# A change to a kernel

A Trainium2 kernel in raw Bass. Each change is traced through the code before it is run; then its result is given, and at the end why.

## The inputs

From the reference program:

~~~python
D_MODEL = 1024
BATCH = 1
SEQ = 512
DEPTH = 2
GRID_W = 64
CTX_LEN = 256
EPS = 1e-6
ADA_CHUNKS = 6
MLA_HEADS = 4
MLA_NOPE = 64
MLA_ROPE = 32
MLA_QK = MLA_NOPE + MLA_ROPE
MLA_V = 64
MLA_Q_LORA = 192
MLA_KV_LORA = 128
ROPE_THETA = 10000.0
Q_BLOCK = 128
GDN_HEADS = 4
GDN_DK = 128
GDN_DV = 128
GDN_CONV = 3
GDN_CHUNK = 64
POOL_WINDOWS = (2, 4, 8, 16)
POOL_GROUP = 64
POOL_WIDTH = POOL_GROUP * len(POOL_WINDOWS)
D_MIX = MLA_HEADS * MLA_V + GDN_HEADS * GDN_DV + POOL_WIDTH
N_EXPERTS = 16
EC_CAPACITY_FACTOR = 2
D_EXPERT = 512
IN_SPLITS = (MLA_Q_LORA, MLA_KV_LORA, MLA_ROPE,
             GDN_HEADS * GDN_DK, GDN_HEADS * GDN_DK, GDN_HEADS * GDN_DV, GDN_HEADS * GDN_DV,
             2 * GDN_HEADS, 2 * GDN_HEADS, POOL_WIDTH)
IN_COLS = sum(IN_SPLITS)
kernel_name = "hybrid_mla_gdn_pool_ecmoe_dit"
~~~

The reference program's inputs, by name, type and shape:

~~~text
x: float32 [1, 512, 1024]
c: float32 [1, 1024]
ctx: float32 [1, 256, 1024]
c_ctx: float32 [1024]
ada_w: float32 [2, 1024, 6144]
ada_b: float32 [2, 6144]
norm1_g: float32 [2, 1024]
norm2_g: float32 [2, 1024]
w_in: float32 [2, 1024, 2672]
mla_q_a_norm: float32 [2, 192]
mla_w_uq: float32 [2, 192, 384]
mla_kv_a_norm: float32 [2, 128]
mla_w_ukv: float32 [2, 128, 512]
mla_q_norm: float32 [2, 96]
mla_k_norm: float32 [2, 96]
gdn_conv_w: float32 [2, 3, 1536]
gdn_a_log: float32 [2, 2, 4]
gdn_dt_bias: float32 [2, 2, 4]
gdn_norm_g: float32 [2, 128]
pool_w: float32 [2, 4, 64, 64]
pool_scale: float32 [2, 256]
w_out: float32 [2, 1024, 1024]
moe_router: float32 [2, 1024, 16]
moe_w_gate: float32 [2, 16, 1024, 512]
moe_w_up: float32 [2, 16, 1024, 512]
moe_w_down: float32 [2, 16, 512, 1024]
~~~

## The kernel

This version passes the check below. Parts that the changes do not touch are left out, as marked.

~~~python
from contextlib import ExitStack
import numpy as np
import concourse.bass as bass
from concourse import mybir
F32 = mybir.dt.float32
ALU = mybir.AluOpType
ACT = mybir.ActivationFunctionType
AX = mybir.AxisListType
P = 128
D = 1024
KD = D // P
CTX = 256
# ... lines 13 to 24 left out
GH = 4
# ... lines 26 to 36 left out
LEVELS = 7
HALF = P // 2
# ... lines 39 to 58 left out
SLOT_COLS = 256
# ... lines 60 to 64 left out
IN_LOADS = [("pool", OFF[9], OFF[10]), ("qlkv", 0, SLOT_COLS), ("kvr", SLOT_COLS, OFF[3])]
IN_LOADS += [("qkv%d" % j, OFF[3] + 256 * j, OFF[3] + 256 * (j + 1)) for j in range(6)]
IN_LOADS += [("z%d" % j, OFF[6] + 256 * j, OFF[6] + 256 * (j + 1)) for j in range(2)]
def shape_constants():
    s = np.arange(P)
    out = {"k_ident": np.eye(P, dtype=np.float32)}
    out["k_tri"] = np.stack([s[:, None] <= s[None, :], s[:, None] >= s[None, :]], 1).astype(np.float32)
    lev = np.zeros((P, 2, LEVELS, HALF), np.float32)
    half = HALF * (s // HALF)[:, None] + np.arange(HALF)[None, :]
    for n in range(LEVELS - 1):
        b = 1 << n
        same = (s[:, None] // (2 * b)) == (half // (2 * b))
        low_row, low_col = (s[:, None] // b) % 2 == 0, (half // b) % 2 == 0
        lev[:, 0, n] = same & ~low_row & low_col
        lev[:, 1, n] = same & low_row & ~low_col
    lev[:, :, LEVELS - 1] = (s[:, None] == half)[:, None, :]
    out["k_lev"] = lev
# ... lines 82 to 103 left out
def build_program(nc, A, out):
    ctx = ExitStack()
    with ctx:
# ... lines 107 to 112 left out
        ring = sb("ring", [P, SLOTS, KD * SLOT_COLS])
        big = sb("big", [P, 12 * T])
        sz = sb("sz", [P, 4 * T])
        dT = sb("dT", [P, 2, T])
# ... lines 117 to 120 left out
        lev = sb("lev", [P, 2, LEVELS, HALF])
        wbuf = sb("wbuf", [P, 2 * GH * HALF])
# ... lines 123 to 140 left out
        psum = ctx.enter_context(nc.psum_tensor("psum", [P, BANKS, 512], F32))
# ... lines 142 to 144 left out
        def at(t, first, shape):
            n = int(np.prod(shape))
            v = t[:, first:first + n]
            if len(shape) == 2:
                return v.rearrange("p (a b) -> p a b", a=shape[0])
            if len(shape) == 3:
                return v.rearrange("p (a b c) -> p a b c", a=shape[0], b=shape[1])
            if len(shape) == 4:
                return v.rearrange("p (a b c d) -> p a b c d", a=shape[0], b=shape[1], c=shape[2])
            return v
# ... lines 155 to 169 left out
        rtrow = dT[0:N_EXP, :, :].rearrange("p c t -> p (c t)")[:, 2 * SLOT_COLS:2 * SLOT_COLS + T]
# ... lines 171 to 189 left out
        gEB = [at(arena, (10 + d) * G1, (GH, P)) for d in range(2)]
        gV = [at(arena, (12 + d) * G1, (GH, P)) for d in range(2)]
        gK = [at(arena, (14 + d) * G1, (GH, P)) for d in range(2)]
        gKD = [at(arena, (16 + d) * G1, (GH, P)) for d in range(2)]
        lent = ring[:, LENT:SLOTS, :].rearrange("p s c -> p (s c)")
        gX = at(lent, 0, (2, GH, P))
# ... lines 196 to 201 stand in the diff
        gZ = at(wbuf, 0, (GH, HALF))
        eye = lev[:, 0, LEVELS - 1, :]
        szT = at(sz, 0, (4, T))
        arow = dT[:, :, :].rearrange("p c t -> p (c t)")[:, 0:2 * SLOT_COLS].rearrange("p (a c) -> p a c", a=2)
        hrow = at(big, 0, (NT, D))
        n_slot = KD * SLOT_COLS
# ... lines 208 to 210 left out
        places = [at(big, NT * D, (KD, SLOT_COLS)), xT[:, :, 0:CTX], at(sz, 0, (2, D)), at(arena, 7 * T, (2, D)),
                  at(big, CT * D, (2, D)), at(big, CT * D + n_slot, (2, D))]
        assert CTX == SLOT_COLS and NT * D + n_slot <= 12 * T
# ... lines 214 to 217 left out
        tkw = dT[0:CTX_ROW + N_EXP, :, :].rearrange("p c t -> p (c t)")[:, 2 * SLOT_COLS:2 * SLOT_COLS + SEQ]
# ... lines 219 to 291 left out
        def product_ready(eng, key, i=None):
            b, n, per = where[key]
            eng.wait_ge(bank_full[b], plus(n + 1, per, i))
            return psum[:, b, :]
        def read_out(ins, key):
            ins.then_inc(bank_free[where[key][0]], 1)
        def evacuated(eng, key, i=None):
            b, n, per = where[key]
            eng.wait_ge(bank_free[b], plus(n + 1, per, i))
# ... lines 301 to 342 left out
        def _(pe):
            held = []
            def claim(key):
                while turn[0] % BANKS in held:
                    turn[0] += 1
                b = turn[0] % BANKS
                turn[0] += 1
                if uses[b]:
                    pe.wait_ge(bank_free[b], uses[b])
                where[key] = (b, uses[b], 0)
                uses[b] += 1
                return psum[:, b, :]
            def done(ins, key):
                ins.then_inc(bank_full[where[key][0]], 1)
# ... lines 357 to 369 left out
            def stay_warm(n):
# ... lines 371 to 376 left out
                for _ in range(n):
                    pe.matmul(psum[:, b, :], lhsT=lev[:, 0, 0:2, :], rhs=lev[:, 0:2, 0:4, :], start=True, stop=True)
            def sum_over_partitions(l, which, sqs, sqd):
# ... lines 380 to 382 left out
                lat = claim(("ss", l, which, 1))
                need = which == 1 or l == 0
                con = claim(("ss", l, which, 0)) if need else None
                pe.wait_ge(s[sqd], KD)
                done(pe.matmul(lat, lhsT=ones[:, :], rhs=sqsum[:, CTX:T], start=True, stop=True), ("ss", l, which, 1))
                if need:
                    done(pe.matmul(con[:, 0:CTX], lhsT=ones[:, :], rhs=sqsum[:, 0:CTX], start=True, stop=True),
# ... lines 390 to 392 left out
            def ada_columns(a, o):
                evacuated(pe, ("ar", a))
                for j in range(SLOT_COLS // P):
# ... lines 396 to 399 left out
            def ada_load(half):
                a = ada[0]
                key = ("ar", a)
                if half == 0:
                    ada[1] = claim(key)
                    held.append(where[key][0])
                    ada[2] = weights(("ada", a, None))
                for k in range(half * KD // 2, (half + 1) * KD // 2):
                    r = 32 * (k % 4)
                    m = pe.matmul(ada[1][r:r + 32, 0:SLOT_COLS], lhsT=scol[:, 2 * k:2 * k + 32], rhs=ada[2][:, k, :],
                                  start=half == 0, stop=half == 1)
                if half == 1:
                    if not ada_starts(a):
                        m = ada_columns(a - 1, ada[1][:, SLOT_COLS:])
                    done(m, key)
# ... lines 415 to 417 left out
            def ada_last(a):
                key = ("am", a)
                b = claim(key)
                done(ada_columns(a, b), key)
            pe.wait_ge(s_ident, 16 * 3)
            b = claim("c")
            done(pe.transpose(b[:, 0:16], cstage, ident[0:16, 0:16]), "c")
# ... lines 425 to 427 left out
            for k in range(KD):
                for half, tiles in enumerate((range(0, 4), range(4, 6))):
                    key = ("x", k, half)
                    b = claim(key)
                    for j, i in enumerate(tiles):
                        m = pe.transpose(b[:, j * P:(j + 1) * P], xin[:, i, k * P:(k + 1) * P], ident[:, :])
                    done(m, key)
            for l in range(DEPTH):
# ... lines 436 to 440 left out
                b = claim(("cols", l))
                done(pe.transpose(b[:, 0:N_COLS], pstage[0:N_COLS, :], ident[0:N_COLS, 0:N_COLS]), ("cols", l))
# ... lines 443 to 466 left out
                def token_rows(key, src, ts, r=0):
                    n = src.shape[0]
                    b = claim(key)
                    for i in ts:
                        m = pe.transpose(b[:, i * n:(i + 1) * n], src[:, i * P:(i + 1) * P], ident[r:r + n, r:r + n])
                    done(m, key)
# ... lines 473 to 496 left out
                b = claim(("rs", l))
# ... lines 498 to 509 left out
                done(m, ("rs", l))
# ... lines 511 to 513 left out
                def project(n):
# ... lines 515 to 517 left out
                    b = claim(key)
# ... lines 519 to 523 left out
                    done(m, key)
                def turn_rows(n):
                    kind, i = jobs[n]
                    key = (kind + "t", l, i)
                    b = claim(key)
# ... lines 529 to 531 left out
                    done(m, key)
# ... lines 533 to 543 left out
                for m in range(8, 12):
                    qkv(m, qkv_segs(m))
                    if m >= 8:
                        for c in (2 * m - 16, 2 * m - 15):
                            pe.wait_ge(s["lsq"], c + 1)
                            for g in qkv_segs(c):
                                t0, n = SEGS[g]
                                key = ("ln", l, c, g)
                                b = claim(key)
                                done(pe.matmul(b[:, 0:n], lhsT=ones[:, :], rhs=l2b[:, c % 2, t0:t0 + n], start=True,
                                               stop=True), key)
                def gate_steps():
                    for m in range(4):
# ... lines 557 to 559 left out
                        bs = [(g, key, claim(key)) for g, key in bs]
                        held.extend(where[key][0] for _, key, _ in bs)
                        for k in range(KD):
                            for g, key, b in bs:
# ... lines 564 to 566 left out
                                if k == KD - 1:
                                    done(x, key)
# ... lines 569 to 575 left out
                def scores(i, h):
                    k0 = 0
                    for part, nk in enumerate(keys_of(i)):
                        key = ("s", l, i, h, part)
                        b = claim(key)
                        done(pe.matmul(b[:, 0:nk * P], lhsT=QT[0:QK, h, i * P:(i + 1) * P],
# ... lines 582 to 590 left out
                def weighted(n):
                    i, h = calls[n]
                    nk = sum(keys_of(i))
                    if h == 0:
                        claim(("o", l, i))
# ... lines 596 to 604 left out
                    else:
                        done(m, ("o", l, i))
                        held.remove(where[("o", l, i)][0])
                def turn_attention(n):
                    i, h = calls[n]
                    if h == H - 1:
                        key = ("at", l, i)
                        b = claim(key)
# ... lines 613 to 615 left out
                        done(m, key)
                scores(*calls[0])
                for n, (i, h) in enumerate(calls):
# ... lines 619 to 624 left out
                    for part, nk in enumerate(keys_of(i)):
                        key = ("pt", l, i, h, part)
                        b = claim(key)
# ... lines 628 to 630 left out
                        done(m, key)
# ... lines 632 to 638 left out
                for c in range(2):
                    for g in segs:
                        key = ("pm", l, c, g)
                        b = claim(key)
                        pe.wait_ge(s["pool"], c + 1)
                        t0, n = SEGS[g]
                        done(pe.matmul(b[:, 0:n], lhsT=poolw[:, c, :], rhs=dT[:, c, t0:t0 + n], start=True,
# ... lines 646 to 648 left out
                b = claim(("gc", l))
# ... lines 650 to 656 left out
                done(m, ("gc", l))
                pe.wait_ge(s["lmul"], 2 * GH)
                j_out = 0 if need_ctx else CT
                def heads(key, f, wait=None):
                    b = claim(key)
                    for h in range(GH):
                        m = f(b[:, h * P:(h + 1) * P], h)
                    done(m, key)
                def gdn_piece(what, j, d):
# ... lines 666 to 668 left out
                    if what == "g" and j == 0:
                        heads(("g", l, j, d), lambda o, h: pe.matmul(
                            o, lhsT=gb[:, 0, i, d * GH + h:d * GH + h + 1].to_broadcast([P, P]), rhs=tri[:, d, :],
# ... lines 672 to 683 left out
                    elif what == "wt":
# ... lines 685 to 687 left out
                        heads(("wt", l, j, d), lambda o, h: pe.matmul(
                            o, lhsT=gK[d][:, h, :], rhs=gX[:, d, h, :], start=True, stop=True))
                    elif what == "v":
# ... lines 691 to 694 left out
                        b = claim(("v", l, j, d))
                        for h in range(GH):
                            o = b[:, h * P:(h + 1) * P]
                            m = pe.matmul(o, lhsT=gX[:, d, h, :], rhs=gV[d][:, h, :], start=True, stop=j == 0)
                            if j:
                                m = pe.matmul(o, lhsT=gK[d][:, h, :], rhs=S[:, d, h, :], start=False, stop=True)
                        done(m, ("v", l, j, d))
                    elif what == "go" and use_o:
                        b = claim(("go", l, j, d))
# ... lines 704 to 712 left out
                        done(m, ("go", l, j, d))
                    elif what == "st" and j < NT - 1:
                        evacuated(pe, ("v", l, j, d))
                        heads(("st", l, j, d), lambda o, h: pe.matmul(
                            o, lhsT=gKD[d][:, h, :], rhs=gV[d][:, h, :], start=True, stop=True))
                def gdn_between(j, slot):
                    for what, i, d in between(j, slot):
                        gdn_piece(what, i, d)
                    if l == 0:
# ... lines 722 to 727 stand in the diff
                evacuated(pe, ("gc", l))
                b = claim(("gt", l))
                done(pe.transpose(b[0:2 * NT * GH, 0:P], gc.rearrange("p d i h -> p (d i h)"), ident[:, :]), ("gt", l))
                for j in range(NT):
                    x = gXC[j % 2]
                    pe.wait_ge(s["ml"], (LEVELS - 1) * j + 1)
                    for d in range(2):
# ... lines 735 to 742 stand in the diff
                    for n in range(1, LEVELS - 1):
                        pe.wait_ge(s["ml"], (LEVELS - 1) * j + n + 1)
                        for d in range(2):
                            key = ("z", l, j, d, n)
# ... lines 747 to 755 stand in the diff
                            pe.wait_ge(s["x0"], j + 1)
                        for d in range(2):
                            key = ("x", l, j, d, n)
                            b = claim(key)
                            evacuated(pe, ("z", l, j, d, n))
                            for h in range(GH):
# ... lines 762 to 769 stand in the diff
                    key = ("z6", l, j)
                    b = claim(key)
                    for d in range(2):
# ... lines 773 to 780 stand in the diff
                    b = claim(key)
                    evacuated(pe, ("z6", l, j))
                    for h in range(GH):
                        for d in range(2):
                            r = rows_of[d]
                            m = pe.matmul(b[r, h * HALF:(h + 1) * HALF], lhsT=x[r, d, 0, h, :], rhs=gZ[r, h, :],
                                          start=True, stop=True)
                    done(m, key)
                    gdn_between(j, 2 * LEVELS - 2)
                for what in ("wt", "v", "go"):
                    for d in range(2):
                        gdn_piece(what, NT - 1, d)
                def head_squares(h):
                    pe.wait_ge(s["osq"], h + 1)
                    for g in segs:
                        t0, n = SEGS[g]
                        key = ("on", l, h, g)
                        b = claim(key)
                        done(pe.matmul(b[:, 0:n], lhsT=ones[:, :], rhs=sqb[:, h % 2, t0:t0 + n], start=True,
                                       stop=True), key)
                out_w, out_b = {}, {}
                def out_part(n, ks):
                    if n // 2 not in out_w:
                        out_w[n // 2] = weights(("out", l, n // 2))
                    if n not in out_b:
                        out_b[n] = [(g, claim(("y", l, n, g))) for g in segs]
                        held.extend(where[("y", l, n, g)][0] for g in segs)
                    w, c = out_w[n // 2], n % 2 * P
                    for k in ks:
                        if k in OUT_GDN:
                            pe.wait_ge(s["mixd"], k - OUT_GDN[0] + 1)
                        for g, b in out_b[n]:
# ... lines 813 to 815 left out
                            if k == OUT_GDN[-1]:
                                done(m, ("y", l, n, g))
# ... lines 818 to 834 left out
                bs = [(g, claim(("rtT", l, g))) for g in segs]
                for k in range(KD):
                    pe.wait_ge(s["h2"], k + 1)
                    for g, b in bs:
# ... lines 839 to 841 left out
                        if k == KD - 1:
                            done(m, ("rtT", l, g))
# ... lines 844 to 846 left out
                def token_major(ts):
                    for i in ts:
                        for q in range(2):
                            key = ("hr", l, i, q)
                            b = claim(key)
# ... lines 852 to 854 left out
                            done(m, key)
                token_major((CT, CT + 1))
                pe.wait_ge(s["aff"], 1)
                for g in segs:
                    key = ("aT", l, g)
                    b = claim(key)
# ... lines 861 to 863 left out
                    done(m, key)
# ... lines 865 to 872 left out
                for g in reversed(segs):
                    key = ("tk", l, g)
                    b = claim(key)
# ... lines 876 to 878 left out
                    done(m, key)
# ... lines 880 to 1024 left out
                turn_tokens(lambda name: claim(("first", l, name)), lambda m, name: done(m, ("first", l, name)),
# ... lines 1026 to 1094 left out
        def _(sp):
# ... lines 1096 to 1112 left out
            def part_of_pair(n, l, first, part):
# ... lines 1114 to 1120 left out
                if part < SLOTS:
                    sp.dma_start(slot(n, KD // 2, 2 * SLOT_COLS), src).then_inc(slot_full[slot_of[n]], 16)
# ... lines 1123 to 1222 left out
        def _(act):
# ... lines 1224 to 1244 left out
            def ada_mods(a, b):
                return act.copy(modraw[:, 2 * a:2 * a + 2, :].rearrange("p m c -> p (m c)"), b[:, 0:4])
            def ada_out(a):
                key = ("ar", a)
                b = product_ready(act, key)
                m = act.copy(arow[:, a % 2, :], b[:, 0:SLOT_COLS])
                if not ada_starts(a):
                    m = ada_mods(a - 1, b[:, SLOT_COLS:])
# ... lines 1253 to 1270 left out
            def narrow(l, name, dst, gs):
                for g in gs:
# ... lines 1273 to 1275 left out
                    read_out(act.copy(dst[:, t0:t0 + n], b[0:dst.shape[0], 0:n]), key)
# ... lines 1277 to 1285 left out
            for k in range(KD):
                b = product_ready(act, ("x", k, 1))
                read_out(act.copy(xT[:, k, 512:T], b[:, 0:256]), ("x", k, 1))
# ... lines 1289 to 1294 left out
            for dst, name in ((tri[:, :, :], "k_tri"), (rope[:, :, :, :], "k_rope"),
                              (poolc[:, :, :], "k_pool"), (lev[:, :, :, :], "k_lev")):
                act.dma_start(dst, A[name]).then_inc(s_const, 16)
            for l in range(DEPTH):
# ... lines 1299 to 1312 left out
                for c in range(2):
                    for g in segs:
# ... lines 1315 to 1317 left out
                        read_out(act.copy(U[:, c, UO[g]:UO[g] + n], b[:, 0:n]), key)
# ... lines 1319 to 1328 left out
                for g in (0, 1):
                    t0, n = SEGS[g]
                    b = product_ready(act, ("in", l, "kvr", g))
                    act.copy(kabrow[:, t0:t0 + n], b[64:64 + KAB, 0:n])
# ... lines 1333 to 1341 left out
                def turned(n):
# ... lines 1343 to 1346 left out
                    read_out(act.copy(dst, b[0:QK, :].rearrange("p (h c) -> p h c", h=H)), key)
# ... lines 1348 to 1401 left out
                def turned_att(i):
                    b = product_ready(act, ("at", l, i))
                    read_out(act.copy(QT[:, 0:2, i * P:(i + 1) * P],
                                      b[:, 0:2 * P].rearrange("p (c t) -> p c t", c=2)), ("at", l, i))
                def gate_out(m):
                    for g in segs:
# ... lines 1408 to 1410 left out
                        read_out(act.copy(szT[:, m, t0:t0 + w], b[:, 0:w]), key)
# ... lines 1412 to 1414 left out
                for n, (i, h) in enumerate(calls):
# ... lines 1416 to 1436 left out
                    if len(parts) == 2:
# ... lines 1438 to 1441 left out
                        read_out(act.copy(PTs[l][n % 2][:, 4:6, :].rearrange("p j c -> p (j c)"), b[:, 0:2 * P]), key)
# ... lines 1443 to 1446 left out
                act.copy(mixT[:, 0:2, t_first:T], QT[:, 0:2, t_first:T]).then_inc(s["att"], 1)
# ... lines 1448 to 1492 left out
                read_out(act.copy(grow, b[0:2 * NT * GH, 0:P]), ("gt", l))
                evacuated(act, ("gt", l))
                act.dma_start(gD[l].rearrange("d i h c -> (d i h) c"), grow).then_inc(s["grow"], 16)
                act.wait_ge(s["grow"], 16)
                for d in range(2):
                    decay_rows(1, d)
                for j in range(NT):
                    gdn_between(j, 0)
                    for n in range(1, LEVELS - 1):
                        gdn_between(j, 2 * n - 1)
                        for d in range(2):
                            key = ("x", l, j, d, n)
                            b = product_ready(act, key)
                            read_out(act.copy(gXC[j % 2][:, d, :, :, :].rearrange("p x h c -> p (x h c)"), b), key)
                        gdn_between(j, 2 * n)
                    key = ("z6", l, j)
                    b = product_ready(act, key)
                    read_out(act.mul(gZ.rearrange("p h c -> p (h c)"), b[:, 0:GH * HALF], -1.0), key)
                    gdn_between(j, 2 * LEVELS - 3)
                    gdn_between(j, 2 * LEVELS - 2)
                for d in range(2):
                    gdn_piece("wt", NT - 1, d)
                for d in range(2):
# ... lines 1516 to 1537 left out
                for g in reversed(segs):
                    t0, n = SEGS[g][0] // P, SEGS[g][1] // P
                    here = range(t0, t0 + n)
                    for i in [i for i in here if i in (CT, CT + 1)] + [i for i in reversed(here) if i not in (CT, CT + 1)]:
                        for q in range(2):
                            b = product_ready(act, ("hr", l, i, q))
                            read_out(act.copy(hrow[:, i, q * 512:(q + 1) * 512], b), ("hr", l, i, q))
# ... lines 1545 to 1555 left out
                def tokens(name_of, i, q):
                    key = name_of("x%d" % q)
                    b = product_ready(act, key, i)[:, 0:4 * CAP].rearrange("p (k c) -> p k c", k=2)
                    copy_slots(act.copy, b, xs, q, need_ctx, lambda m: read_out(m, key))
                by_dma = need_ctx
                def pair(here, i, nxt):
                    def copy_out(name, dst):
                        b = product_ready(act, here(name), i)
                        read_out(act.copy(dst, b[:, 0:dst.shape[1]]), here(name))
# ... lines 1565 to 1592 left out
            for i in range(CT, NT):
                b = product_ready(act, ("out", i, 0))
                read_out(act.copy(orow[:, i - CT, 0:512], b), ("out", i, 0))
        @block.vector
        def _(dve):
            chain = [0, 0]
            def link(ins, l):
                chain[l] += 1
                ins.then_inc(sems[l]["dve"], 1)
                dve.wait_ge(sems[l]["dve"], chain[l])
# ... lines 1603 to 1619 left out
            def modulation(l, part):
                m0, m1 = ((0, 2 * KD), (2 * KD, 6 * KD))[part]
                x = mods_of[l][:, m0:m1, :]
                link(dve.tensor_tensor(x, x, cols[:, m0:m1].unsqueeze(2).to_broadcast([P, m1 - m0, 2]), ALU.add), l)
                m0, c0 = ((KD, COL_N1), (4 * KD, COL_N2))[part]
                dve.scalar_tensor_tensor(
                    out=amod_of[l][:, part, :, :], in0=mods_of[l][:, m0:m0 + KD, :], scalar=1.0,
                    in1=cols[:, c0:c0 + KD].unsqueeze(2).to_broadcast([P, KD, 2]), op0=ALU.add,
# ... lines 1628 to 1630 left out
            def ada_out(a):
                key = ("ar", a)
                b = product_ready(dve, key)
                dve.tensor_copy(arow[:, a % 2, :], b[:, 0:SLOT_COLS])
                read_out(ada_mods(a - 1, b[:, SLOT_COLS:]), key)
# ... lines 1636 to 1640 left out
            for l in range(DEPTH):
# ... lines 1642 to 1692 left out
                link(dve.reciprocal(rs12[:, :, 1:2], rs12[:, :, 1:2]), l)
                link(dve.reciprocal(rs12[:, i0:NT, 0:1], rs12[:, i0:NT, 0:1]), l)
                b = product_ready(dve, ("kab", l))[:, 0:NT * KAB].rearrange("p (i c) -> p i c", i=NT)
                dve.wait_ge(s["par"], 16 * PAR_DMAS)
                link(dve.tensor_tensor(abw[:, 0, :, :], b[:, :, ROPE:ROPE + 8], gpar[:, 1, :].unsqueeze(1).to_broadcast(
# ... lines 1698 to 1706 left out
                def scale_rows(n):
# ... lines 1708 to 1717 left out
                    else:
# ... lines 1719 to 1721 left out
                        link(dve.tensor_copy(r[:, :, NOPE:QK], krp[:, i, :].unsqueeze(1).to_broadcast([P, H, ROPE])),
# ... lines 1723 to 1726 left out
                    link(dve.tensor_tensor(rtmp, r, r, ALU.mult), l)
                    dve.tensor_reduce(ss4[:, n % 2, :], rtmp, AX.X, ALU.add).then_inc(s["row1"], 1)
                def norm_rows(n):
                    dve.wait_ge(s["rowr"], n + 1)
                    link(dve.reciprocal(ss4[:, n % 2, :], ss4[:, n % 2, :]), l)
                    r = rows[:, n % 2, :, :]
                    dve.tensor_tensor(r, r, ss4[:, n % 2, :].unsqueeze(2).to_broadcast([P, H, QK]), ALU.mult
                                      ).then_inc(s["rowa"], 1)
                def outer_taps(m, gs=None):
                    for g in gs or qkv_segs(m):
# ... lines 1737 to 1741 left out
                        link(dve.scalar_tensor_tensor(out=a, in0=b[:, 0:n - 1], scalar=cols[:, COL_CONV + m:
# ... lines 1743 to 1757 left out
                def gate_decays():
                    dve.wait_ge(s["abln"], 1)
                    link(dve.scalar_tensor_tensor(out=abe[:, :, :], in0=abw[:, 0, :, :], scalar=0.0, in1=abe[:, :, :],
                                                  op0=ALU.max, op1=ALU.add), l)
                    dve.scalar_tensor_tensor(out=gb[:, 0, :, :], in0=abe[:, :, :], scalar=-1.0,
                                             in1=ealog.unsqueeze(1).to_broadcast([P, NT, 8]), op0=ALU.mult,
                                             op1=ALU.mult)
                    link(dve.tensor_scalar(abw[:, 1, :, :], abw[:, 1, :, :], 1.0, None, ALU.add), l)
# ... lines 1766 to 1774 left out
                def row_max(n):
# ... lines 1776 to 1781 left out
                    for part, nk in enumerate(parts):
                        b = product_ready(dve, ("s", l, i, h, part))
                        link(dve.reduce_max(mx[:, n % 2, part:part + 1], b[:, 0:nk * P], AX.X), l)
# ... lines 1785 to 1787 left out
                def attention_out(n):
# ... lines 1789 to 1791 left out
                    if i >= CT:
                        link(dve.tensor_tensor(rden, sm[:, i % 2, :, 0], sm[:, i % 2, :, 1], ALU.add), l)
                    else:
                        link(dve.tensor_copy(rden, sm[:, i % 2, :, 0]), l)
                    link(dve.reciprocal(rden, rden), l)
                    b = product_ready(dve, ("o", l, i))
                    for c in range(2):
                        m = dve.tensor_tensor(
                            att_of(i)[:, c, :].rearrange("p (h c) -> p h c", h=2),
                            b[:, c * P:(c + 1) * P].rearrange("p (h c) -> p h c", h=2),
                            rden[:, 2 * c:2 * c + 2].unsqueeze(2).to_broadcast([P, 2, DV]), ALU.mult)
# ... lines 1803 to 1828 left out
                for d in range(2):
                    link(dve.tensor_tensor(bg[:, d, :, :], bg[:, d, :, :], gb[:, 1, :, d * GH:(d + 1) * GH],
# ... lines 1831 to 1833 left out
                rows_of = [slice(r * HALF, (r + 1) * HALF) for r in range(2)]
                def gdn_piece(what, j, d):
# ... lines 1836 to 1838 left out
                    if what == "g":
# ... lines 1840 to 1845 left out
                        dve.tensor_tensor(gE[j % 2][d], b, g1.unsqueeze(2).to_broadcast([P, GH, P]), ALU.subtract)
# ... lines 1847 to 1850 left out
                        dve.tensor_copy(gt4[:, j % 2, d, 1, :], b[:, :, end]).then_inc(s["xg"], 1)
                    elif what == "kk":
                        b = product_ready(dve, key).rearrange("p (h c) -> p h c", h=GH)
                        dve.wait_ge(s["eb"], 2 * j + d + 1)
                        if j:
                            dve.wait_ge(s["ml"], (LEVELS - 1) * j)
# ... lines 1857 to 1864 stand in the diff
                        x = gE[j % 2][d].rearrange("p h c -> p (h c)")
                        read_out(dve.tensor_tensor(x, b, x, ALU.mult), key)
                    elif what == "kv":
                        key = ("kr", l, j, d)
                        b = product_ready(dve, key).rearrange("p (h c) -> p h c", h=GH)
                        dve.wait_ge(s["dex"], 2 * j + d + 1)
                        dve.tensor_tensor(gK[d], b, bg[:, d, i, :].unsqueeze(2).to_broadcast([P, GH, P]), ALU.mult)
                        read_out(dve.tensor_tensor(gKD[d], b, gt4[:, j % 2, d, 0, :].unsqueeze(2).to_broadcast(
# ... lines 1873 to 1876 left out
                        read_out(dve.tensor_tensor(gV[d], b, be.unsqueeze(2).to_broadcast([P, GH, P]), ALU.mult), key)
# ... lines 1878 to 1902 left out
                eyes = eye.unsqueeze(1).to_broadcast([P, GH, HALF])
# ... lines 1904 to 1906 left out
                for j in range(NT):
                    for d in range(2):
                        key = ("t0", l, j, d)
                        b = product_ready(dve, key)[:, 0:GH * HALF].rearrange("p (h c) -> p h c", h=GH)
                        read_out(dve.tensor_tensor(gXC[j % 2][:, d, 1, :, :], eyes, b, ALU.subtract), key)
                    gdn_between(j, 0)
                    for n in range(1, LEVELS - 1):
                        for d in range(2):
                            key = ("z", l, j, d, n)
                            b = product_ready(dve, key)[:, 0:GH * HALF].rearrange("p (h c) -> p h c", h=GH)
                            read_out(dve.tensor_tensor(gW[:, d, :, :], eyes, b, ALU.subtract), key)
                        gdn_between(j, 2 * n - 1)
                        gdn_between(j, 2 * n)
                    gdn_between(j, 2 * LEVELS - 3)
                    key = ("u6", l, j)
                    b = product_ready(dve, key)[:, 0:GH * HALF].rearrange("p (h c) -> p h c", h=GH)
                    for d in range(2):
                        r, c = rows_of[d], rows_of[1 - d]
                        m = dve.tensor_copy(gX[r, d, :, c], b[r, :, :])
                    read_out(m, key)
                    gdn_between(j, 2 * LEVELS - 2)
# ... lines 1928 to 1933 left out
                for h in range(GH):
# ... lines 1935 to 1937 left out
                    link(dve.tensor_tensor(o, o, r, ALU.mult), l)
# ... lines 1939 to 1955 left out
                link(dve.tensor_reduce(rt6[:, i0:NT], b, AX.X, ALU.max), l)
                a = aff[:, i0:NT, :]
                r = rt6[:, i0:NT].unsqueeze(2).to_broadcast([P, nt, N_EXP])
                link(dve.tensor_tensor(a, b, r, ALU.subtract), l)
# ... lines 1960 to 1963 left out
                link(dve.tensor_reduce(rt6[:, i0:NT], a, AX.X, ALU.add), l)
                link(dve.reciprocal(rt6[:, i0:NT], rt6[:, i0:NT]), l)
# ... lines 1966 to 1975 left out
                for r8 in range(CAP_L // 8):
                    best = top_gate[0:np_, 8 * r8:8 * r8 + 8]
                    link(dve.max(best, w), l)
                    link(dve.max_index(top_token[0:np_, 8 * r8:8 * r8 + 8], best, w), l)
                    if r8 < CAP_L // 8 - 1:
                        link(dve.match_replace(w, best, w, -1.0), l)
                for g in reversed(segs):
                    r, cap = (slice(0, N_EXP), CAP_L) if g else (slice(CTX_ROW, CTX_ROW + N_EXP), CAP_C)
                    for x, src in enumerate((top_token, top_gate)):
                        m = dve.tensor_copy(top_rows[r, x, :].rearrange("p (a c) -> p a c", c=cap),
                                            src[r, 0:cap].unsqueeze(1).to_broadcast([N_EXP, P // cap, cap]))
# ... lines 1987 to 2009 left out
                def pair(here, i, nxt):
# ... lines 2011 to 2014 left out
                    dve.tensor_copy(gnow.unsqueeze(1), now).then_inc(s["cur"], 1)
# ... lines 2016 to 2068 left out
        def _(pool):
            chain = [0, 0]
            def link(ins, l):
                chain[l] += 1
                ins.then_inc(sems[l]["pool_e"], 1)
                pool.wait_ge(sems[l]["pool_e"], chain[l])
# ... lines 2075 to 2099 left out
            for l in range(DEPTH):
# ... lines 2101 to 2116 left out
                for c in range(2):
# ... lines 2118 to 2120 left out
                    link(pool.tensor_tensor(BA[:, 1:UW], u[:, 1:UW], u[:, 0:UW - 1], ALU.add), l)
                    link(pool.tensor_tensor(BB[:, 2:UW - 1], BA[:, 1:UW - 2], BA[:, 3:UW], ALU.add), l)
                    if c == 1:
                        link(pool.tensor_tensor(BA[:, 4:UW - 3], BB[:, 2:UW - 5], BB[:, 6:UW - 1], ALU.add), l)
                        link(pool.tensor_tensor(BB[:, 8:UW - 7], BA[:, 4:UW - 11], BA[:, 12:UW - 3], ALU.add), l)
                    for half, src in ((0, BA), (1, BB)):
                        r = slice(64 * half, 64 * half + 64)
                        for g in segs:
                            t0, n = SEGS[g]
                            link(pool.tensor_scalar(dT[r, c, t0:t0 + n], src[r, UO[g]:UO[g] + n], poolc[r, c, 16:17],
                                                    None, ALU.mult), l)
                    for g in segs:
                        t0, n = SEGS[g]
                        x = dT[:, c, t0:t0 + 8]
                        link(pool.tensor_tensor(x, x, poolc[:, c, 0:8], ALU.mult), l)
                        x = dT[:, c, t0 + n - 8:t0 + n]
                        link(pool.tensor_tensor(x, x, poolc[:, c, 8:16], ALU.mult), l)
                        x = dT[:, c, t0:t0 + n]
# ... lines 2139 to 2141 left out
                        else:
                            link(m, l)
                if l == 0:
                    pool.wait_ge(s["zrow"], 1)
                    pool.dma_start(accD.rearrange("(i p) d -> p i d", p=P),
                                   zeros.unsqueeze(1).to_broadcast([P, SEQ // P, D])).then_inc(s["scat"], 16)
                pool.wait_ge(s["par"], 16 * PAR_DMAS)
                jobs, units = row_jobs(l)
                for n, (kind, i) in enumerate(jobs):
                    pool.wait_ge(s["rowa"], n + 1)
                    r = rows[:, n % 2, :, :]
                    w = rown[:, 0 if kind == "k" else 1, :].unsqueeze(1).to_broadcast([P, H, QK])
                    m = pool.tensor_tensor(r, r, w, ALU.mult)
                    if i >= CT:
                        link(m, l)
                        x = r[:, :, NOPE:QK]
                        link(pool.tensor_tensor(rot1, x, rope[:, i - CT, 0, :].unsqueeze(1).to_broadcast(
# ... lines 2159 to 2161 left out
                        for a in range(2):
                            link(pool.tensor_tensor(rot2[:, :, :, a, :], x4[:, :, :, 1 - a, :],
                                                    s4[:, :, a, :].unsqueeze(1).to_broadcast([P, H, 2, ROPE // 4]),
# ... lines 2165 to 2170 left out
                rows_of = [slice(r * HALF, (r + 1) * HALF) for r in range(2)]
                j_out = 0 if need_ctx else CT
                for d in range(2):
                    link(pool.memset(gX[rows_of[1 - d], d, :, rows_of[d]], 0.0), l)
                def decays(j):
                    for d in range(2):
# ... lines 2177 to 2179 left out
                        i = tile_of(d, j)
                        pool.tensor_tensor(gEB[d], gE[j % 2][d], gb[:, 1, i, d * GH:(d + 1) * GH].unsqueeze(2)
                                           .to_broadcast([P, GH, P]), ALU.mult).then_inc(s["eb"], 1)
                    for d in range(2):
                        if need_ctx or tile_of(d, j) >= CT:
                            pool.wait_ge(s["eb"], 2 * j + d + 1)
# ... lines 2186 to 2192 stand in the diff
                        evacuated(pool, ("kk", l, j, d))
                    if j:
                        product_ready(pool, ("z", l, j - 1, 1, 4))
                    masked(0)
                    pool.wait_ge(s["ml"], (LEVELS - 1) * j + 1)
                    if j >= 2:
                        product_ready(pool, ("u6", l, j - 2))
                    pool.tensor_tensor(gXC[j % 2][:, :, 0, :, :], eye.unsqueeze(1).unsqueeze(1).to_broadcast(
                        [P, 2, GH, HALF]), gML[0], ALU.subtract).then_inc(s["x0"], 1)
# ... lines 2202 to 2213 left out
                for j in range(NT):
                    for d in range(2):
                        product_ready(pool, ("t0", l, j, d))
                    pool.wait_ge(s["x0"], j + 1)
                    masked(2)
                    for n in range(3, LEVELS - 1):
                        product_ready(pool, ("z", l, j, 1, n - 2))
                        masked(n)
                    if j + 1 < NT:
                        decays(j + 1)
                    for d in range(2):
                        evacuated(pool, ("x", l, j, d, LEVELS - 2))
                        if j:
                            product_ready(pool, ("v", l, j - 1, d))
                    pool.wait_ge(s["ml"], (LEVELS - 1) * (j + 1))
                    if j + 1 < NT:
# ... lines 2230 to 2237 stand in the diff
                        begin(j + 1)
                        queries(j + 1)
                product_ready(pool, ("rt", l))
                pool.memset(tkw, -2.0).then_inc(s["tok"], 1)
                for j in range(SEQ // CAP_L):
                    m = pool.tensor_scalar(tokrow[:, j * CAP_L:(j + 1) * CAP_L], iota[:, 0:CAP_L], float(j * CAP_L),
# ... lines 2244 to 2280 left out
def copy_slots(copy, b, xs, q, need_ctx, finish):
    lat = b[:, :, 0:2 * CAP_L].rearrange("p k (e c) -> p k e c", e=2)
    m = copy(xs[:, 2 * q:2 * q + 2, :, 0:CAP_L], lat)
    if need_ctx:
        con = b[:, :, 2 * CAP_L:2 * CAP].rearrange("p k (e c) -> p k e c", e=2)
        m = copy(xs[:, 2 * q:2 * q + 2, :, CAP_L:CAP], con)
# ... lines 2287 to 2303 left out
~~~

## The check

Each version is built for the chip and then run in the instruction-level simulator with its race detector on. The run must end, and the outputs must be finite and agree with the reference within bounds. A version can fail by a data race, a semaphore race, a deadlock, NaN or inf, wrong values, a read of memory that it has not written, or a refusal by the build. The simulator fills memory that was never written with NaN and refuses most reads of bytes that still belong to an earlier tile.

## Change 1, to the kernel above

~~~diff
--- before.py
+++ after.py
@@ -196,6 +196,7 @@
         gXC = [at(lent, 2 * G1 + 2 * q * G1, (2, 2, GH * HALF)).rearrange("p d x (h c) -> p d x h c", h=GH)
                for q in range(2)]
         gAC = at(lent, 6 * G1, (2, GH, HALF))
+        gAS = at(dT[:, :, :].rearrange("p c t -> p (c t)"), 2 * SLOT_COLS, (2, GH, HALF))
         gAO = [at(lent, 7 * G1 + q * GH * HALF, (GH, HALF)) for q in range(2)]
         gML = [at(mlaw, q * G1, (2, GH, HALF)) for q in range(2)]
         gW = at(wbuf, 0, (2, GH, HALF))
@@ -722,6 +723,7 @@
                         if slot < 2 * ADA_CHUNK:
                             ada_load(slot % 2)
                 rows_of = [slice(r * HALF, (r + 1) * HALF) for r in range(2)]
+                across = [(rows_of[r], rows_of[1 - r]) for r in range(2)]
                 for what in ("g", "kk", "qk"):
                     for d in range(2):
                         gdn_piece(what, 0, d)
@@ -735,8 +737,8 @@
                         key = ("t0", l, j, d)
                         b = claim(key)
                         for h in range(GH):
-                            for r in rows_of:
-                                m = pe.matmul(b[r, h * HALF:(h + 1) * HALF], lhsT=gML[0][r, d, h, :], rhs=eye[r, :],
+                            for r, o in across:
+                                m = pe.matmul(b[o, h * HALF:(h + 1) * HALF], lhsT=gML[0][r, d, h, :], rhs=eye[r, :],
                                               start=True, stop=True)
                         done(m, key)
                     gdn_between(j, 0)
@@ -747,9 +749,9 @@
                             b = claim(key)
                             evacuated(pe, ("x", l, j, d, n - 1) if n > 1 else ("t0", l, j, d))
                             for h in range(GH):
-                                for r in rows_of:
-                                    m = pe.matmul(b[r, h * HALF:(h + 1) * HALF], lhsT=gML[n % 2][r, d, h, :],
-                                                  rhs=x[r, d, 1, h, :], start=True, stop=True)
+                                for r, o in across:
+                                    m = pe.matmul(b[r, h * HALF:(h + 1) * HALF], lhsT=gML[n % 2][o, d, h, :],
+                                                  rhs=x[o, d, 1, h, :], start=True, stop=True)
                             done(m, key)
                         gdn_between(j, 2 * n - 1)
                         if n == 1:
@@ -762,8 +764,8 @@
                                 for r in rows_of:
                                     pe.matmul(b[r, h * HALF:(h + 1) * HALF], lhsT=gW[r, d, h, :],
                                               rhs=x[r, d, 0, h, :], start=True, stop=True)
-                                for r in rows_of:
-                                    m = pe.matmul(b[r, (GH + h) * HALF:(GH + h + 1) * HALF], lhsT=x[r, d, 0, h, :],
+                                for r, o in across:
+                                    m = pe.matmul(b[o, (GH + h) * HALF:(GH + h + 1) * HALF], lhsT=x[r, d, 0, h, :],
                                                   rhs=gW[r, d, h, :], start=True, stop=True)
                             done(m, key)
                         gdn_between(j, 2 * n)
@@ -773,8 +775,8 @@
                         evacuated(pe, ("x", l, j, d, LEVELS - 2))
                     for h in range(GH):
                         for d in range(2):
-                            m = pe.matmul(b[rows_of[d], h * HALF:(h + 1) * HALF], lhsT=gAO[j % 2][rows_of[1 - d], h, :],
-                                          rhs=x[rows_of[1 - d], d, 1, h, :], start=True, stop=True)
+                            m = pe.matmul(b[rows_of[d], h * HALF:(h + 1) * HALF], lhsT=gAO[j % 2][rows_of[d], h, :],
+                                          rhs=x[rows_of[d], d, 1, h, :], start=True, stop=True)
                     done(m, key)
                     gdn_between(j, 2 * LEVELS - 3)
                     key = ("u6", l, j)
@@ -1857,8 +1859,9 @@
                         for r in range(2):
                             c = slice(r * HALF, (r + 1) * HALF)
                             dve.tensor_tensor(gAC[c, d, :, :], b[c, :, c], gEB[d][c, :, c], ALU.mult)
+                            dve.tensor_tensor(gAS[rows_of[1 - r], d, :, :], b[c, :, c], gEB[d][c, :, c], ALU.mult)
                         c, r = rows_of[d], rows_of[1 - d]
-                        read_out(dve.tensor_tensor(gAO[j % 2][r, :, :], b[r, :, c], gEB[d][r, :, c], ALU.mult), key)
+                        read_out(dve.tensor_tensor(gAO[j % 2][c, :, :], b[r, :, c], gEB[d][r, :, c], ALU.mult), key)
                     elif what == "qk" and use_o:
                         b = product_ready(dve, key)
                         dve.wait_ge(s["dm"], 2 * (j - j_out) + d + 1)
@@ -2186,7 +2189,7 @@
                             pool.tensor_tensor(gE[j % 2][d], gE[j % 2][d], tri[:, d, :].unsqueeze(1).to_broadcast(
                                 [P, GH, P]), ALU.mult).then_inc(s["dm"], 1)
                 def masked(n):
-                    pool.tensor_tensor(gML[n % 2], gAC, lev[:, :, n, :].unsqueeze(2).to_broadcast([P, 2, GH, HALF]),
+                    pool.tensor_tensor(gML[n % 2], gAS if n else gAC, lev[:, :, n, :].unsqueeze(2).to_broadcast([P, 2, GH, HALF]),
                                        ALU.mult).then_inc(s["ml"], 1)
                 def begin(j):
                     for d in range(2):
@@ -2230,8 +2233,8 @@
                         pool.wait_ge(s["eb"], 2 * j + 4)
                         if j + 1 >= j_out:
                             pool.wait_ge(s["dm"], 2 * (j + 1 - j_out) + 2)
-                    link(pool.tensor_copy(gX[rows_of[0], :, :, rows_of[0]], gXC[j % 2][rows_of[0], :, 1, :, :]), l)
-                    pool.tensor_copy(gX[rows_of[1], :, :, rows_of[1]], gXC[j % 2][rows_of[1], :, 1, :, :]
+                    link(pool.tensor_copy(gX[rows_of[0], :, :, rows_of[0]], gXC[j % 2][rows_of[1], :, 1, :, :]), l)
+                    pool.tensor_copy(gX[rows_of[1], :, :, rows_of[1]], gXC[j % 2][rows_of[0], :, 1, :, :]
                                      ).then_inc(s["xd"], 1)
                     pool.wait_ge(s["xd"], j + 1)
                     if j + 1 < NT:
~~~

### Trace

1. The diff, hunk by hunk.
   - `gAS`: a new view of `dT`, flat columns 512 up, shape (2, GH, HALF).
   - `across`: PE pairs (r, o) of a half and the opposite half.
   - `t0`: output moves from half r to half o.
   - `z`: `gML[n % 2]` and `x[.., 1, ..]` are read from o; output stays on r.
   - `x`: the second product (columns (GH+h)*64) goes to o.
   - `z6`: both operands come from `rows_of[d]`, formerly `rows_of[1 - d]`.
   - DVE `kk`: an added write of `gAS` in the opposite half; `gAO` now lands on c.
   - Pool `masked(n)`: reads `gAS` for n > 0, `gAC` for n = 0.
   - Pool: the two diagonal copies into `gX` read the opposite half of `gXC[..., 1]`.

2. Does `gAS` fit, and who else uses those bytes? The range is 2*4*64 = 512 fp32, columns 512..1023. T = CTX + SEQ = 768, so `dT` has 1536 columns per partition and the range is in bounds. `arow` is columns 0..511, so the `ada_out` rows copied during layer 0's GDN do not overlap. `rtrow` and `tkw` start at column 512 and do overlap, as do the pool-branch results in `dT[:, c, t0:t0 + n]`.

3. Earlier users of the range. Pool writes `dT`, the PE waits `s["pool"]` and reads `rhs=dT[:, c, t0:t0 + n]` for `pm`. Those matmuls precede `gdn_piece("kk", 0, d)` on the PE. DVE writes `gAS` only after `product_ready(dve, key)` for `kk`. The Trainium skill's TensorE page states that matmuls start and complete in program order, so the `pm` reads have finished by then. The chain Pool, PE, DVE closes both the overwrite and the read before it.

4. Later users. `pool.memset(tkw, -2.0)` stands after `product_ready(pool, ("rt", l))`, hence after the GDN loop on Pool and on the PE. The last reads of `gAS` are `masked(5)` for the last j, also on Pool, followed by `pool.wait_ge(s["ml"], (LEVELS - 1) * (j + 1))`. Those reads have completed. The writer of `rtrow` is not printed; router work follows the GDN output in the printed order, so nothing printed contradicts the sequence.

5. Is `gAS` written before it is read, and not overwritten early? `begin(j)` waits `evacuated(pool, ("kk", l, j, d))`; the increment is on the `gAO` product, after the `gAC` and `gAS` writes on DVE's FIFO, for d = 0 and 1. All 128 partitions and both d are covered: r = 0 fills rows 64..127, r = 1 fills 0..63. For j = 1 the DVE waits `ml >= 6`; Pool issues masked(0)..masked(5), six per j, so all reads of j = 0 are over. For j = 3 it waits 18, the same count. Closed.

6. Values at `t0`. Call block r the diagonal block of half r. `gML[0]` at `masked(0)` comes from `gAC`, unswapped. `b[o] = gML[0][r].T @ eye[r]` puts block r on o. DVE writes `eyes - b` into `gXC[.., 1, ..]`, so plane 1 is swapped. `eye[s, c]` is 1 where s % 64 = c, identical in both halves. Pool's plane 0 remains unswapped.

7. Values at `z`, n = 1, 2, 5. `gML[1]`, `gML[0]`, `gML[1]` now come from `gAS`, hence swapped. Does the mask suit a swapped block? For n <= 5, 2b <= 64, and `half` carries the offset of s's own half, so `lev[:, d, n]` has the same pattern in both halves. `lhsT=gML[o]` and `rhs=x[o, d, 1]` are both block r, on equal partitions; output on r makes `gW` unswapped.

8. Values at `x`. The first product, `gW[r].T @ x[r, d, 0]`, goes to r: plane 0 stays unswapped. The second, `x[r, d, 0].T @ gW[r]`, goes to o: plane 1 stays swapped. ACT copies the whole bank into `gXC`, so the next n meets the same layout.

9. Values at `z6`, `u6` and the copies. For d = 0, `gAO` holds rows 64..127 by columns 0..63, now stored on partitions 0..63. Block 1 of plane 1 lies on rows 0..63. Both operands at `rows_of[0]` are thus the former pair. d = 1 mirrors it. `u6` uses plane 0 and `gZ` on `rows_of[d]`, both unswapped. The diagonal copies read `rows_of[1]` into `rows_of[0]` and back, undoing the swap. The values agree throughout.

10. `gAO` reuse: the write for j = 2 waits `ml >= 12`, which includes masked(5) of j = 1, behind `product_ready(pool, ("z", l, 1, 1, 3))`; the PE issued that after `z6` of j = 0. Closed. `gAC` is still guarded by the same wait.

11. Operands. The DVE additions read one PSUM and one SBUF input on half c and write SBUF on the other half; only one input is in SBUF, so the two-quadrant hang does not apply. Pool's copies move 64 partitions between starts 0 and 64. The Trainium skill's GPSIMD page gives each core its own 16 partitions for ordinary work and does not say whether a shifted copy is refused. As for order, the input was made by ACT and awaited through `evacuated(pool, ("x", l, j, d, LEVELS - 2))`, so no earlier Pool instruction supplies it.

12. PSUM on the PE: can two row tiles meet in one bank and quadrant? In `x`, bank b gets row half 1 to q2,q3 at h*64, then row half 0 to q2,q3 at (GH+h)*64, back to back. Formerly each quadrant got one row half. The Trainium skill's PSUM page says two TensorE writes from different row tiles of one tiling mode into one bank × quadrant collide on silicon. No wait separates them; they share one engine's queue. Their columns are disjoint, and each matmul is `start=True, stop=True`, so no partial sum is lost and queue order gives right values. In `t0`, `z` and `z6` each quadrant has one row half. This stays a real silicon risk; whether the check models concurrent row tiles is not shown.

13. Weighing: layout, waits and buffer lifetime all close. The riskiest new buffer access is `gAS` in `dT`, closed by `product_ready` for `kk` after `pm` and by the `ml` wait. What remains open is the row-tile overlap in `x`, a possible bank conflict, and the shifted Pool copy. Neither is certain under an instruction-level check that takes one engine's matmuls in order, so a pass is forecast, with a bank conflict as the main alternative.

Verdict before the run: it passes the check (chance of passing: 68 in 100).

### Result

The version failed with a data race.

~~~text
PsumBankConflict: PSUM bank conflict (core 0): PE WRITE(psum) and the earlier PE WRITE(psum) both use PSUM bank 5, partitions 64-95, and nothing orders them: the earlier instruction is PE instruction #933 and engine PE is only synchronized with PE instructions through #919. PSUM collision: two Tensor Engine matmuls from different row tiles (stationary operands at SBUF partitions 64 and 0, tiling mode 64x64) write the same PSUM bank quadrant (partitions 64-127 and 64-127) without ordering. The PE array runs different row tiles of one tiling mode concurrently; on trn2 this is NRT error 1004 (PSUM_COLLISION) at 4 or more fp32 columns per matmul and silently wrong sums at 1-2 columns.
Prior Instruction I-1373 :  PE Matmult out=[dt.float32@psum_set+264704:[[4096, 64], [1, 64]]] in=[dt.float32@ring_set+795648:[[12288, 64], [1, 64]], dt.float32@wbuf_set+32768:[[512, 64], [1, 64]]] start_tensor_calc=True stop_tensor_calc=True tile_size=(64, 64) tile_position=(64, 64) 
Current Instruction I-1374 :  PE Matmult out=[dt.float32@psum_set+264960:[[4096, 64], [1, 64]]] in=[dt.float32@wbuf_set:[[512, 64], [1, 64]], dt.float32@ring_set+9216:[[12288, 64], [1, 64]]] start_tensor_calc=True stop_tensor_calc=True tile_size=(64, 64) tile_position=(0, 64) 
~~~

## Trying a fix

Step 12 found it: bank 5, partitions 64-95, receives the first product from SBUF partition 64 (I-1373), then `b[o, ...]` from partition 0 (I-1374), unordered. Separating the planes into the two claimed banks leaves each quadrant one row tile, keeps the swap and adds no claim.

~~~diff
--- before.py
+++ after.py
@@ -748,5 +748,6 @@
                             key = ("z", l, j, d, n)
                             b = claim(key)
-                            evacuated(pe, ("x", l, j, d, n - 1) if n > 1 else ("t0", l, j, d))
+                            for e in range(2):
+                                evacuated(pe, ("x", l, j, e, n - 1) if n > 1 else ("t0", l, j, e))
                             for h in range(GH):
                                 for r, o in across:
@@ -757,15 +758,19 @@
                         if n == 1:
                             pe.wait_ge(s["x0"], j + 1)
-                        for d in range(2):
-                            key = ("x", l, j, d, n)
+                        for plane in range(2):
+                            key = ("x", l, j, plane, n)
                             b = claim(key)
-                            evacuated(pe, ("z", l, j, d, n))
-                            for h in range(GH):
-                                for r in rows_of:
-                                    pe.matmul(b[r, h * HALF:(h + 1) * HALF], lhsT=gW[r, d, h, :],
-                                              rhs=x[r, d, 0, h, :], start=True, stop=True)
-                                for r, o in across:
-                                    m = pe.matmul(b[o, (GH + h) * HALF:(GH + h + 1) * HALF], lhsT=x[r, d, 0, h, :],
-                                                  rhs=gW[r, d, h, :], start=True, stop=True)
+                            for d in range(2):
+                                evacuated(pe, ("z", l, j, d, n))
+                            for d in range(2):
+                                for h in range(GH):
+                                    c = slice((d * GH + h) * HALF, (d * GH + h + 1) * HALF)
+                                    for r, o in across:
+                                        if plane == 0:
+                                            m = pe.matmul(b[r, c], lhsT=gW[r, d, h, :], rhs=x[r, d, 0, h, :],
+                                                          start=True, stop=True)
+                                        else:
+                                            m = pe.matmul(b[o, c], lhsT=x[r, d, 0, h, :], rhs=gW[r, d, h, :],
+                                                          start=True, stop=True)
                             done(m, key)
                         gdn_between(j, 2 * n)
@@ -1503,8 +1508,8 @@
                     for n in range(1, LEVELS - 1):
                         gdn_between(j, 2 * n - 1)
-                        for d in range(2):
-                            key = ("x", l, j, d, n)
-                            b = product_ready(act, key)
-                            read_out(act.copy(gXC[j % 2][:, d, :, :, :].rearrange("p x h c -> p (x h c)"), b), key)
+                        bs = [product_ready(act, ("x", l, j, plane, n)) for plane in range(2)]
+                        for plane, b in enumerate(bs):
+                            read_out(act.copy(gXC[j % 2][:, :, plane, :, :].rearrange("p d h c -> p d (h c)"),
+                                              b.rearrange("p (d c) -> p d c", d=2)), ("x", l, j, plane, n))
                         gdn_between(j, 2 * n)
                     key = ("z6", l, j)
~~~

In `x`, bank 0 of each pair is written r to r and bank 1 r to o, so no quadrant meets two row tiles. ACT waits for both banks before overwriting plane 0, which the second products still read; `z` waits for both copies. Each bank still fills 512 columns and the claim order is unchanged. A left-out user of the per-d keys, or a fault in `gAS` or the shifted Pool copies that the conflict hid, is the remaining risk. Chance of passing: 77 in 100.

The patched version passed the check.

The run confirms that the bank conflict is gone and that the check finds no other fault; it was not run on a chip. The patch cures the fault and keeps the swapped layout. It also adds order: the `x` products of d = 0 now also wait for `z` of d = 1, and ACT copies nothing until both banks are full. The doubled wait before `z` was not tested alone.

## Why change 1 failed

The rule stands in the message and in the Trainium skill's PSUM page: matmuls from different row tiles of one tiling mode may not write one bank and quadrant unordered, and neither queue order nor disjoint columns is enough. Before the change both products wrote `b[r, ...]` from operands on half `r`, so each quadrant met one row half. The change sent the second product to `b[o, ...]` in the same bank, so each quadrant met both. On trn2 this collision is error 1004: each matmul writes 64 columns, and the message gives that error from 4 columns up.

The trace in hindsight. Step 12 found the place and called it a silicon risk, but its claim that "queue order gives right values" is false. The page it cited has the collision per bank and quadrant, so disjoint columns do not help, and it leaves the ordering of different row tiles to software. Step 12 had itself noted that each quadrant formerly got one row half. Step 13 then ranked the conflict as merely possible and rested the pass on an unstated limit of the check. The lines decide it: no wait stands between the two matmuls. The patched version needs none there, since each plane has its own bank.

To carry over. When a change moves a matmul's operands or its output to other partitions or another bank, list per PSUM bank and quadrant the row tiles that write it. Writes to one bank and quadrant from two different row tiles of one tiling mode that no wait or explicit drain orders can collide, whatever their columns and queue order.
